# Convolution, two product-key expert layers and differential attention in one forward pass

A Trainium2 kernel in Tile, and a series of changes to it. Each change is traced through the code, then its result is given.

The kernel keeps the hidden state of 272 tokens in `hT` and runs a convolution module, an expert layer, differential attention, a second expert layer and a final norm. Each `peer` call streams 128 `u` blocks: block `b` writes its Gelu result into slot `b` of `act0` (from slot 104 on, `actb`), and each `gbatch` builds the gate matrix of eight tokens, multiplies it into the slots already filled and copies it into eight columns of every later slot. Until block `S0`, the slots of `act0` from `S0` up serve as scratch: `carve` hands out the query, top-16, index and meta-token buffers there. The selection work waits in the list `tasks` and is released by `credit`, which grows per `u` block and is capped at 3.0; within one block the Gelu write comes first, then a query block, then tasks, then `gbatch`. Scratch and activations share one tile, so overlapping accesses take effect in the order of the code; afterwards 128 `v` blocks use the slots, which are read in pairs through `split_x` (the first pair already in `u` block 126).

## The inputs

The reference program's inputs, by name, type and shape:

~~~text
x: float32 [1, 256, 1024]
meta_tokens: float32 [16, 1024]
a_norm_g: float32 [1, 1024]
a_pw1_w: float32 [1, 1024, 2048]
a_pw1_b: float32 [1, 2048]
a_dw_w: float32 [1, 31, 1024]
a_dw_b: float32 [1, 1024]
a_ln_g: float32 [1, 1024]
a_ln_b: float32 [1, 1024]
a_pw2_w: float32 [1, 1024, 1024]
a_pw2_b: float32 [1, 1024]
kv_norm_g: float32 [1024]
w_kv: float32 [1024, 2048]
b_norm_g: float32 [1, 1024]
b_wq: float32 [1, 1024, 1024]
b_lambda_q1: float32 [1, 64]
b_lambda_k1: float32 [1, 64]
b_lambda_q2: float32 [1, 64]
b_lambda_k2: float32 [1, 64]
b_subln_g: float32 [1, 128]
b_wo: float32 [1, 1024, 1024]
f_norm_g: float32 [2, 1024]
f_wq: float32 [2, 1024, 2048]
f_subkey1: float32 [2, 128, 128]
f_subkey2: float32 [2, 128, 128]
f_u: float32 [2, 16384, 1024]
f_v: float32 [2, 16384, 1024]
final_norm_g: float32 [1024]
~~~

## The kernel

This version passes the check below.

~~~python
import math
from contextlib import ExitStack
import numpy as np
import concourse.bass as bass
import concourse.tile as tile
from concourse import mybir
F32 = mybir.dt.float32
F32R = mybir.dt.float32r
I32 = mybir.dt.int32
U32 = mybir.dt.uint32
AF = mybir.ActivationFunctionType
ALU = mybir.AluOpType
AX = mybir.AxisListType
P = 128
D = 1024
ND = D // P
M = 16
N = 256
T = M + N
CW = 31
EPS = 1e-6
NEG = -3.0e38
LAM_INIT = 0.8 - 0.6 * math.exp(-0.3)
VECS = ["a_norm", "dw_b", "ln_g", "ln_b", "pw2_b", "kv_norm", "b_norm", "f_norm0", "f_norm1",
        "final_norm", "pw1_ba", "pw1_bg"]
VI = {n: i for i, n in enumerate(VECS)}
C_IDENT, C_IOTA, C_FOLD = 0, 128, 256
C_LOW = 272
C_MASK = C_LOW
C_ROPE = C_MASK + 128
CW_TOT = C_ROPE + 4 * T
PE_TAPS = [13] * 8
LAG = 3
GB = 8
QS = 2
S0 = 50
SE = 126
I0 = 104
def shape_consts():
    c = np.zeros((P, CW_TOT), np.float32)
    c[:, C_IDENT:C_IDENT + P] = np.eye(P, dtype=np.float32)
    c[:, C_IOTA:C_IOTA + P] = np.arange(P, dtype=np.float32)[None]
    for p in range(P):
        c[p, C_FOLD + p % M] = 1.0
    q = np.arange(P)
    c[:, C_MASK:C_MASK + P] = np.where(q[None, :] <= q[:, None], 3.0e38, NEG).astype(np.float32)
    inv = np.float32(500000.0) ** (-np.arange(0, 16, 2, dtype=np.float32) / np.float32(16))
    ang = (np.arange(T, dtype=np.float32)[:, None] * inv[None, :].astype(np.float32)).astype(np.float32)
    cos = np.cos(ang.astype(np.float64)).astype(np.float32)
    sin = np.sin(ang.astype(np.float64)).astype(np.float32)
    ct = np.ones((P, T), np.float32)
    st = np.zeros((P, T), np.float32)
    for comp in range(2):
        for half in range(2):
            b = comp * 64 + half * 8
            ct[b:b + 8] = cos.T
            st[b:b + 8] = sin.T if half else -sin.T
    c[:, C_ROPE:C_ROPE + T] = ct
    c[:, C_ROPE + T:C_ROPE + 2 * T] = st
    c[:, C_ROPE + 2 * T:C_ROPE + 3 * T] = ct * np.float32(0.125)
    c[:, C_ROPE + 3 * T:C_ROPE + 4 * T] = st * np.float32(0.125)
    return c
def build(tc, a, out_ap):
    nc = tc.nc
    V, S, PE, SY, GP = nc.vector, nc.scalar, nc.tensor, nc.sync, nc.gpsimd
    PSUM = bass.MemoryType.PSUM
    root = ExitStack()
    def pool(st, name, bufs, side="left", space=None):
        kw = dict(name=name, bufs=bufs)
        if space is not None:
            kw["space"] = space
        else:
            kw["side"] = side
        return st.enter_context(tc.tile_pool(**kw))
    cp = pool(root, "consts", 1)
    rawp = pool(root, "raw", 3)
    hlp = pool(root, "hl", 5)
    hT = cp.tile([P, ND, T], F32, name="hT")
    vec = cp.tile([P, len(VECS), ND], F32, name="vec")
    SY.dma_start(out=vec, in_=a["vecs"])
    cst = cp.tile([P, C_LOW], F32, name="cst")
    one1 = cp.tile([P, 1], F32, name="one1")
    V.memset(one1, 1.0)
    ones = one1.to_broadcast([P, P])
    ident = cst[:, C_IDENT:C_IDENT + P]
    iota = cst[:, C_IOTA:C_IOTA + P]
    fold = cst[:, C_FOLD:C_FOLD + M]
    def vcol(name, dt):
        return vec[:, VI[name], dt:dt + 1]
    def psum_pool(st, tag):
        return pool(st, "ps" + tag, 1, space=PSUM)
    class PS:
        def __init__(self, st, tag, mm=3, tr=1):
            self.p = psum_pool(st, tag)
            self.n_mm, self.n_tr = mm, tr
        def mm(self):
            return self.p.tile([P, 512], F32, name="mm", bufs=self.n_mm)
        def gg(self):
            return self.p.tile([P, 1024], F32, name="gg", bufs=2)
        def tr(self):
            return self.p.tile([P, 512], F32, name="tr", bufs=self.n_tr)
    H = ND // 2
    scrap = cp.tile([P, 1], F32, name="scrap")
    def preload(func):
        tc.keep_in_program_order(S.activation(scrap, one1, func))
    class Stream:
        def __init__(self, src, n):
            self.src, self.n, self.at, self.ready = src, n, 0, []
        def pull(self):
            raw = rawp.tile([P, ND, P], F32, name="raw")
            SY.dma_start(out=raw, in_=self.src(self.at))
            self.at += 1
            parts = []
            for k in range(2):
                hi = hlp.tile([P, H, P], F32R, name="hi")
                lo = hlp.tile([P, H, P], F32R, name="lo")
                r = raw[:, k * H:(k + 1) * H, :]
                S.activation(hi, r, AF.Copy)
                V.tensor_tensor(out=lo, in0=r, in1=hi.bitcast(F32), op=ALU.subtract)
                parts.append((hi, lo))
            self.ready.append(parts)
        def get(self):
            if not self.ready:
                self.pull()
            return self.ready.pop(0)
        def __iter__(self):
            for b in range(self.n):
                yield b, self.get()
    streams = {"pw1": Stream(lambda j: a["pw1"][j], 16), "pw2": Stream(lambda j: a["pw2"][j], 8),
               "kvq": Stream(lambda j: a["wkvq"][j], 24), "wo": Stream(lambda j: a["wo"][j], 8)}
    for layer in range(2):
        vv = a["fv"][layer].rearrange("(p i) (e c) -> p i e c", i=P, c=P)
        streams["q%d" % layer] = Stream(lambda j, l=layer: a["fwq"][l, j], 16)
        streams["u%d" % layer] = Stream(lambda j, l=layer: a["u"][l, j], P)
        streams["v%d" % layer] = Stream(lambda j, v=vv: v[:, j, :, :], P)
    SY.dma_start(out=hT[:, 0:2, :], in_=a["h0"][:, 0:2, :])
    streams["pw1"].pull()
    for d in range(2, ND, 2):
        SY.dma_start(out=hT[:, d:d + 2, :], in_=a["h0"][:, d:d + 2, :])
    SY.dma_start(out=cst, in_=a["cst"][:, 0:C_LOW])
    def mm24(out, parts, xh, xl, c0, n, halves=(0, 1)):
        for k in halves:
            hi, lo = parts[k]
            for w, x in ((hi, xh), (hi, xl), (lo, xh)):
                for j in range(H):
                    PE.matmul(out, lhsT=w[:, j, :], rhs=x[:, k * H + j, c0:c0 + n],
                              start=(k == 0 and w is hi and x is xh and j == 0),
                              stop=(k == 1 and w is lo and j == H - 1))
    def project_gen(ps, src, xh, xl, c0, ncol, cb):
        st_ = streams[src]
        for b in range(st_.at - len(st_.ready), st_.n):
            parts = st_.get()
            acc = ps.mm()
            mm24(acc[:, :ncol], parts, xh, xl, c0, ncol)
            cb(b, acc)
            yield b
    def project(*args):
        for _ in project_gen(*args):
            pass
    def rsqrt(wk, ps_ap, n, scale, tag="", then=None):
        v = wk.tile([P, n], F32, name="rs_v" + tag)
        s = wk.tile([P, n], F32, name="rs_s" + tag)
        r = wk.tile([P, n], F32, name="rs_r" + tag)
        V.tensor_scalar(out=v, in0=ps_ap, scalar1=scale, scalar2=EPS, op0=ALU.mult, op1=ALU.add)
        S.activation(s, v, AF.Sqrt)
        if then is not None:
            preload(then)
        V.reciprocal(out=r, in_=s)
        V.tensor_tensor(out=s, in0=r, in1=r, op=ALU.mult)
        V.scalar_tensor_tensor(out=s, in0=s, scalar=-0.5, in1=v, op0=ALU.mult, op1=ALU.mult)
        V.scalar_tensor_tensor(out=r, in0=s, scalar=1.5, in1=r, op0=ALU.add, op1=ALU.mult)
        return r
    def pair_squares(wk, src, n):
        out = []
        for d in range(0, ND, 2):
            s0 = wk.tile([P, n], F32, name="sqa", bufs=4)
            s1 = wk.tile([P, n], F32, name="sqb", bufs=2)
            S.activation(s0, src(d), AF.Square)
            S.activation(s1, src(d + 1), AF.Square)
            V.tensor_tensor(out=s0, in0=s0, in1=s1, op=ALU.add)
            out.append(s0)
        return out
    def tok_stat(wk, ps, sq, n, then=None):
        ch = [0, M, M + P] if n == T else [0, P]
        tp = ps.tr()
        for i, x in enumerate(sq):
            for j, c in enumerate(ch):
                PE.matmul(tp[:, j:j + 1], lhsT=x[:, c:c + P], rhs=one1, start=(i == 0 and j == 0),
                          stop=(i == len(sq) - 1), skip_group_check=True)
        return rsqrt(wk, tp[:, 0:len(ch)], len(ch), 1.0 / D, then=then)
    def spread(wk, ps, rt, n):
        ch = [(0, 0, M), (1, M, P), (2, M + P, P)] if n == T else [(0, 0, P), (1, P, P)]
        tp = ps.mm()
        for j, c, w in ch:
            PE.matmul(tp[:, c:c + w], lhsT=rt[0:w, j:j + 1].to_broadcast([w, P]), rhs=ident[0:w, 0:w],
                      start=True, stop=True)
        r = wk.tile([P, n], F32, name="rbc")
        S.activation(r, tp[:, 0:n], AF.Copy)
        return r
    def split_x(src, hi, lo):
        S.activation(hi, src, AF.Copy)
        V.tensor_tensor(out=lo, in0=src, in1=hi.bitcast(F32), op=ALU.subtract)
    def gain_split(gname, xh, xl, c0, n):
        for d in range(ND):
            S.activation(xh[:, d, :], hT[:, d, c0:c0 + n], AF.Copy, scale=vcol(gname, d))
            V.scalar_tensor_tensor(out=xl[:, d, :], in0=hT[:, d, c0:c0 + n], scalar=vcol(gname, d),
                                   in1=xh[:, d, :].bitcast(F32), op0=ALU.mult, op1=ALU.subtract)
    def rms_apply(wk, rstd, gname, xh, xl, c0, n, each=None):
        for d in range(ND):
            t = wk.tile([P, n], F32, name="xn", bufs=2)
            V.scalar_tensor_tensor(out=t, in0=hT[:, d, c0:c0 + n], scalar=vcol(gname, d), in1=rstd,
                                   op0=ALU.mult, op1=ALU.mult)
            split_x(t, xh[:, d, :], xl[:, d, :])
            if each is not None:
                each(d, t)
    def conv():
        st = ExitStack()
        ps = PS(st, "c")
        lp = pool(st, "cl", 1)
        dw = lp.tile([P, ND, CW], F32, name="dw")
        SY.dma_start(out=dw, in_=a["dw"])
        cc = lp.tile([P, ND, T], F32, name="cc")
        xh = lp.tile([P, ND, T], F32R, name="xh")
        xl = lp.tile([P, ND, T], F32R, name="xl")
        wk = pool(st, "cw", 1)
        gain_split("a_norm", xh, xl, 0, T)
        sqs = pair_squares(wk, lambda d: hT[:, d, :], T)
        stat = []
        up = pool(st, "cu", 3)
        dg = pool(st, "cd", 4)
        held = {}
        def cb(b, acc):
            i = b // 2
            if b == 0:
                stat.append(spread(wk, ps, tok_stat(wk, ps, sqs, T, then=AF.Sigmoid), T))
            rstd = stat[0]
            if b % 2 == 0:
                sg = up.tile([P, T], F32, name="sg")
                V.tensor_tensor(out=sg, in0=acc[:, :T], in1=rstd, op=ALU.mult)
                S.activation(sg, sg, AF.Sigmoid, bias=vcol("pw1_bg", i))
                held[i] = sg
                if i == ND - 1:
                    preload(AF.Sqrt)
                return
            u = up.tile([P, CW - 1 + T], F32, name="u", bufs=LAG + 2)
            V.memset(u[:, 0:CW - 1], 0.0)
            V.tensor_tensor(out=u[:, CW - 1:], in0=acc[:, :T], in1=rstd, op=ALU.mult)
            V.scalar_tensor_tensor(out=u[:, CW - 1:], in0=u[:, CW - 1:], scalar=vcol("pw1_ba", i),
                                   in1=held.pop(i), op0=ALU.add, op1=ALU.mult)
            us[i] = u
            if i >= LAG:
                tap_chain([i - LAG])
        def tap_chain(tiles):
            cps = {}
            for i in tiles:
                cps[i] = ps.gg()
                taps = PE_TAPS[i]
                for k in range(taps):
                    g = dg.tile([P, P], F32, name="dg")
                    S.activation(g, ident, AF.Copy, scale=dw[:, i, k:k + 1])
                    PE.matmul(cps[i][:, :T], lhsT=g, rhs=us[i][:, k:k + T], start=(k == 0), stop=(k == taps - 1))
            for k in range(CW):
                for i in tiles:
                    y = cc[:, i, :]
                    if k < PE_TAPS[i]:
                        continue
                    x = us[i][:, k:k + T]
                    if k == PE_TAPS[i]:
                        V.tensor_scalar(out=y, in0=x, scalar1=dw[:, i, k:k + 1], scalar2=vcol("dw_b", i),
                                        op0=ALU.mult, op1=ALU.add)
                    else:
                        V.scalar_tensor_tensor(out=y, in0=x, scalar=dw[:, i, k:k + 1], in1=y,
                                               op0=ALU.mult, op1=ALU.add)
            for i in tiles:
                V.tensor_tensor(out=cc[:, i, :], in0=cps[i][:, :T], in1=cc[:, i, :], op=ALU.add)
        us = {}
        project(ps, "pw1", xh, xl, 0, T, cb)
        for i in range(ND - LAG, ND - 2):
            tap_chain([i])
        tap_chain([ND - 2, ND - 1])
        streams["pw2"].pull()
        mean = ps.mm()
        for d in range(ND):
            PE.matmul(mean[:, :T], lhsT=ones, rhs=cc[:, d, :], start=(d == 0), stop=(d == ND - 1))
        mu = wk.tile([P, T], F32, name="mu")
        V.tensor_scalar(out=mu, in0=mean[:, :T], scalar1=1.0 / D, scalar2=None, op0=ALU.mult)
        def centred(d):
            V.tensor_tensor(out=cc[:, d, :], in0=cc[:, d, :], in1=mu, op=ALU.subtract)
            return cc[:, d, :]
        rs = spread(wk, ps, tok_stat(wk, ps, pair_squares(wk, centred, T), T, then=AF.Silu), T)
        yh = lp.tile([P, ND, T], F32R, name="yh")
        yl = lp.tile([P, ND, T], F32R, name="yl")
        for d in range(ND):
            t = wk.tile([P, T], F32, name="xn", bufs=2)
            V.tensor_tensor(out=t, in0=cc[:, d, :], in1=rs, op=ALU.mult)
            S.activation(t, t, AF.Silu, scale=vcol("ln_g", d), bias=vcol("ln_b", d))
            split_x(t, yh[:, d, :], yl[:, d, :])
        def cb2(b, acc):
            V.scalar_tensor_tensor(out=hT[:, b, :], in0=acc[:, :T], scalar=vcol("pw2_b", b),
                                   in1=hT[:, b, :], op0=ALU.add, op1=ALU.add)
        project(ps, "pw2", yh, yl, 0, T, cb2)
        streams["q0"].pull()
        st.close()
    def top16(src, vals, idx, scr):
        V.max(out=vals[:, 0:8], in_=src)
        V.max_index(out=idx[:, 0:8], in_max=vals[:, 0:8], in_values=src)
        V.match_replace(out=scr, in_to_replace=vals[:, 0:8], in_values=src, imm_value=NEG)
        V.max(out=vals[:, 8:16], in_=scr)
        V.max_index(out=idx[:, 8:16], in_max=vals[:, 8:16], in_values=scr)
    def peer(layer):
        meta = layer == 0
        ncol = T if meta else N
        c0 = T - ncol
        off = ncol - N
        gname = "f_norm%d" % layer
        st = ExitStack()
        stp = ExitStack()
        sts = ExitStack()
        ps = PS(stp, "p%d" % layer)
        act0 = pool(st, "act%d" % layer, 1).tile([P, I0, N], F32, name="act")
        if meta:
            mp = pool(st, "meta", 1, "right")
            xrep = mp.tile([P, D], F32, name="xrep")
            eidx = mp.tile([P, M], I32, name="eidx")
            mgate = mp.tile([P, M], F32, name="mgate")
            mdot = mp.tile([P, M], F32, name="mdot")
        w0 = pool(st, "w0%d" % layer, 1, "right")
        wh0 = w0.tile([P, 2, N], F32R, name="wh0")
        wl0 = w0.tile([P, 2, N], F32R, name="wl0")
        stq = ExitStack()
        qp = pool(stq, "hg%d" % layer, 1)
        gh = qp.tile([P, ND, ncol], F32R, name="gh")
        gl = qp.tile([P, ND, ncol], F32R, name="gl")
        xp = pool(sts, "xn%d" % layer, 1, "right")
        xh = xp.tile([P, ND, ncol], F32R, name="xh")
        xl = xp.tile([P, ND, ncol], F32R, name="xl")
        gp = pool(sts, "g%d" % layer, 1, "right")
        SL = gp.tile([P, 3, N], F32, name="SL")
        flat = act0.rearrange("p i t -> p (i t)")
        pos = [S0 * N]
        def shaped(ap, shape):
            if len(shape) == 1:
                return ap
            names = "abcd"[:len(shape)]
            return ap.rearrange("p (%s) -> p %s" % (" ".join(names), " ".join(names)),
                                **{n_: s_ for n_, s_ in zip(names, shape)})
        def carve(*shape):
            n = int(np.prod(shape))
            ap = flat[:, pos[0]:pos[0] + n]
            pos[0] += n
            assert pos[0] <= I0 * N
            return shaped(ap, shape)
        class Carver:
            def __init__(self):
                self.rings = {}
            def tile(self, shape, dt, name, bufs=1):
                r = self.rings.setdefault(name, [[], 0])
                if len(r[0]) < bufs:
                    r[0].append(carve(*shape[1:]))
                    return r[0][-1]
                r[1] += 1
                return r[0][(r[1] - 1) % bufs]
        wk = Carver()
        norm0 = pos[0]
        for _ in range(2):
            wk.tile([P, ncol], F32, name="xn", bufs=2)
        gain_split(gname, gh, gl, c0, ncol)
        acc0 = ps.mm()
        sqs = pair_squares(wk, lambda d: hT[:, d, c0:], ncol)
        mm24(acc0[:, :ncol], streams["q%d" % layer].get(), gh, gl, 0, ncol)
        rt = tok_stat(wk, ps, sqs, ncol)
        rstd = spread(wk, ps, rt, ncol)
        norm1 = pos[0]
        rtok = carve(2)
        xps = ps.gg() if meta else None
        def each(d, t):
            rep = wk.tile([P, 8, M], F32, name="rep", bufs=2)
            V.tensor_copy(rep, t[:, 0:M].unsqueeze(1).to_broadcast([P, 8, M]))
            PE.transpose(xps[:, d * P:(d + 1) * P], rep.rearrange("p a b -> p (a b)"), ident)
        def normalize():
            V.tensor_copy(rtok, rt[:, 1:3] if meta else rt[:, 0:2])
            rms_apply(wk, rstd, gname, xh, xl, c0, ncol, each if meta else None)
            if meta:
                S.activation(xrep[:, 0:512], xps[:, 0:512], AF.Copy)
                S.activation(xrep[:, 512:1024], xps[:, 512:1024], AF.Copy)
                rep = wk.tile([P, 8, M], F32, name="rep", bufs=2)[0:M]
                V.tensor_copy(rep, ident[0:M, 0:M].unsqueeze(1).to_broadcast([M, 8, M]))
                tp = ps.tr()
                PE.matmul(tp[:, 0:1], lhsT=rep.rearrange("p a b -> p (a b)"), rhs=rt[0:M, 0:1],
                          start=True, stop=True)
                V.tensor_copy(mrt, tp[:, 0:1])
        sk = carve(2, P)
        SY.dma_start(out=sk, in_=a["sk"][layer])
        vals = carve(2, 2, 8, M)
        idxu = carve(2, 2, 8, M).bitcast(U32)
        idxf = carve(2, 2, 8, M)
        ts = carve(2, 8, M)
        posu = carve(2, 8, M).bitcast(U32)
        if meta:
            mrt = carve(1)
            zz = carve(2, 8, P)
            GP.memset(zz, 0.0)
            mvals = carve(2, 1, M)
            midxu = carve(2, 1, M).bitcast(U32)
            midxf = carve(2, 1, M)
            mts = carve(1, M)
            mposu = carve(1, M).bitcast(U32)
        def cand_top(v1, v2, t_out, p_out):
            cand = wk.tile([P, M, M], F32, name="cand", bufs=2)
            scr = wk.tile([P, M * M], F32, name="scr2", bufs=2)
            V.tensor_tensor(out=cand, in0=v1.unsqueeze(2).to_broadcast([P, M, M]),
                            in1=v2.unsqueeze(1).to_broadcast([P, M, M]), op=ALU.add)
            top16(cand.rearrange("p a b -> p (a b)"), t_out, p_out, scr)
        tasks = []
        def cbq(b, acc):
            h, half = b // 2, b % 2
            q = wk.tile([P, ncol], F32, name="qsb", bufs=2)
            S.activation(q, acc[:, :ncol], AF.Copy)
            if meta:
                S.activation(zz[:, half, h, h * M:(h + 1) * M], acc[:, 0:M], AF.Copy)
            sc = ps.gg()
            for t in range(2):
                PE.matmul(sc[:, t * P:(t + 1) * P], lhsT=q[:, off + t * P:off + (t + 1) * P],
                          rhs=sk[:, half, :], start=True, stop=True)
            for t in range(2):
                scr = wk.tile([P, P], F32, name="scr", bufs=2)
                top16(sc[:, t * P:(t + 1) * P], vals[:, t, half, h, :], idxu[:, t, half, h, :], scr)
            if half == 1:
                for t in range(2):
                    tasks.append((2.0, lambda t=t, h=h: cand_top(vals[:, t, 0, h, :], vals[:, t, 1, h, :],
                                                                 ts[:, t, h, :], posu[:, t, h, :])))
        def resolve_half(half, nh, posu_, idxf_, ev, name):
            ns = nh * M
            if name == "d":
                assert norm1 - norm0 >= ns * M
                oh = shaped(flat[:, norm0:norm0 + ns * M], (ns, M))
            else:
                oh = wk.tile([P, ns, M], F32, name="oh" + name)
            oh4 = oh.rearrange("p (h k) r -> p h k r", h=nh)
            def first():
                ru = wk.tile([P, ns], F32, name="ru" + name, bufs=2).bitcast(U32)
                pu = posu_.rearrange("p a b -> p (a b)")
                if half == 0:
                    V.tensor_scalar(out=ru, in0=pu, scalar1=4, scalar2=None, op0=ALU.logical_shift_right)
                else:
                    V.tensor_scalar(out=ru, in0=pu, scalar1=15, scalar2=None, op0=ALU.bitwise_and)
                rf = wk.tile([P, ns], F32, name="rf" + name, bufs=2)
                V.tensor_copy(rf, ru)
                V.tensor_tensor(out=oh, in0=rf.unsqueeze(2).to_broadcast([P, ns, M]),
                                in1=iota[:, 0:M].unsqueeze(1).to_broadcast([P, ns, M]), op=ALU.is_equal)
            def second():
                V.tensor_tensor(out=oh4, in0=oh4,
                                in1=idxf_[:, half].unsqueeze(2).to_broadcast([P, nh, M, M]), op=ALU.mult)
            def third():
                V.tensor_reduce(out=ev, in_=oh, axis=AX.X, op=ALU.add)
            return [(2.5, first), (2.2, second), (2.2, third)]
        def gates(nh, ts_, dl, rt, name):
            V.tensor_tensor(out=dl, in0=ts_, in1=ts_[:, :, 0:1].to_broadcast([P, nh, M]), op=ALU.subtract)
            S.activation(dl, dl, AF.Exp, scale=rt)
            sm = wk.tile([P, nh], F32, name="sm" + name, bufs=2)
            V.tensor_reduce(out=sm, in_=dl, axis=AX.X, op=ALU.add)
            V.reciprocal(out=sm, in_=sm)
            V.tensor_tensor(out=dl, in0=dl, in1=sm.unsqueeze(2).to_broadcast([P, nh, M]), op=ALU.mult)
        def select_tasks():
            ev = carve(2, 3, 8 * M)
            dl = [ev[:, t, 2, :].rearrange("p (h k) -> p h k", h=8) for t in range(2)]
            def to_slots(t):
                tp = ps.tr()
                for i in range(3):
                    PE.transpose(tp[:, i * P:(i + 1) * P], ev[:, t, i, :], ident)
                S.activation(SL[:, :, t * P:(t + 1) * P],
                             tp[:, 0:3 * P].rearrange("p (i t) -> p i t", i=3), AF.Copy)
            r = [(0.4, lambda: V.tensor_copy(idxf, idxu))]
            for t in range(2):
                r.append((0.8, lambda t=t: gates(8, ts[:, t], dl[t], rtok[:, t:t + 1], "d")))
                for half in range(2):
                    r.extend(resolve_half(half, 8, posu[:, t], idxf[:, t], ev[:, t, half, :], "d"))
                r.append((0.1, lambda t=t: to_slots(t)))
            return r
        def meta_tasks():
            ev = carve(3, M)
            def lists(half):
                mps = ps.tr()
                for h in range(8):
                    PE.matmul(mps[:, 0:P], lhsT=zz[:, half, h, :], rhs=sk[:, half, :],
                              start=(h == 0), stop=(h == 7))
                scr = wk.tile([P, P], F32, name="scr", bufs=2)
                top16(mps[:, 0:P], mvals[:, half, 0, :], midxu[:, half, 0, :], scr)
            def cands():
                cand_top(mvals[:, 0, 0, :], mvals[:, 1, 0, :], mts[:, 0, :], mposu[:, 0, :])
                V.tensor_copy(midxf, midxu)
            def rest():
                gates(1, mts, mgate.unsqueeze(1), mrt, "m")
                for half in range(2):
                    for _, f in resolve_half(half, 1, mposu, midxf, ev[:, half, :], "m"):
                        f()
                V.scalar_tensor_tensor(out=ev[:, 2, :], in0=ev[:, 0, :], scalar=128.0, in1=ev[:, 1, :],
                                       op0=ALU.mult, op1=ALU.add)
                V.tensor_copy(eidx, ev[:, 2, :])
            return [(1.2, lambda: lists(0)), (1.2, lambda: lists(1)), (2.2, cands), (2.8, rest)]
        NB = N // GB
        due = [S0 + (i * (SE - S0)) // NB for i in range(NB)]
        acts = [act0]
        def pieces(lo, hi):
            r = []
            if lo < min(hi, I0):
                r.append((acts[0][:, lo:min(hi, I0)], lo, min(hi, I0)))
            if max(lo, I0) < hi:
                r.append((acts[1][:, max(lo, I0) - I0:hi - I0], max(lo, I0), hi))
            return r
        def gbatch(i, cur):
            t0 = i * GB
            gps = ps.gg()
            for s in range(GB // 4):
                A = gp.tile([P, 4, P], F32, name="A", bufs=2)
                B = gp.tile([P, 4, P], F32, name="B", bufs=2)
                ts0 = t0 + 4 * s
                io = iota.unsqueeze(1).to_broadcast([P, 4, P])
                V.tensor_tensor(out=A, in0=io, in1=SL[:, 0, ts0:ts0 + 4].unsqueeze(2).to_broadcast([P, 4, P]),
                                op=ALU.is_equal)
                V.tensor_tensor(out=B, in0=io, in1=SL[:, 1, ts0:ts0 + 4].unsqueeze(2).to_broadcast([P, 4, P]),
                                op=ALU.is_equal)
                for j in range(4):
                    S.activation(A[:, j, :], A[:, j, :], AF.Copy, scale=SL[:, 2, ts0 + j:ts0 + j + 1])
                for j in range(4):
                    c = (4 * s + j) * P
                    PE.matmul(gps[:, c:c + P], lhsT=A[:, j, :], rhs=B[:, j, :], start=True, stop=True)
            gv = gps.rearrange("p (t i) -> p i t", i=P)
            for ap, lo, hi in pieces(0, cur):
                sl = ap[:, :, t0:t0 + GB]
                V.tensor_tensor(out=sl, in0=gv[:, lo:hi, :], in1=sl, op=ALU.mult)
            for ap, lo, hi in pieces(cur, P):
                S.activation(ap[:, :, t0:t0 + GB], gv[:, lo:hi, :], AF.Copy)
        nxt = [0]
        credit = 0.0
        qgen = project_gen(ps, "q%d" % layer, gh, gl, 0, ncol, cbq)
        cbq(0, acc0)
        next(qgen)
        normalize()
        for _ in range(2):
            next(qgen)
        for b, parts in streams["u%d" % layer]:
            acc = ps.mm()
            mm24(acc[:, :N], parts, xh, xl, off, N)
            tau = nxt[0] * GB
            (slot, _, _), = pieces(b, b + 1)
            slot = slot[:, 0]
            if tau > 0:
                tmp = gp.tile([P, N], F32, name="ge")
                S.activation(tmp[:, 0:tau], acc[:, 0:tau], AF.Gelu)
                V.tensor_tensor(out=slot[:, 0:tau], in0=slot[:, 0:tau], in1=tmp[:, 0:tau], op=ALU.mult)
            if tau < N:
                S.activation(slot[:, tau:N], acc[:, tau:N], AF.Gelu)
            if b % QS == QS - 1 and b < 12 * QS:
                next(qgen)
                if b == 12 * QS - 1:
                    assert next(qgen, None) is None
                    stq.close()
                    acts.append(pool(st, "actb%d" % layer, 1).tile([P, P - I0, N], F32, name="actb"))
                    tasks.extend(select_tasks())
                    if meta:
                        tasks.extend(meta_tasks())
            credit = min(credit + 1.8, 3.0)
            while tasks and credit >= tasks[0][0]:
                credit -= tasks[0][0]
                tasks.pop(0)[1]()
            while nxt[0] < NB and due[nxt[0]] <= b:
                assert not tasks and len(acts) == 2
                gbatch(nxt[0], b + 1)
                nxt[0] += 1
            if b == P - 2:
                streams["v%d" % layer].pull()
                split_x(acts[0][:, 0:2], wh0, wl0)
        assert nxt[0] == NB and not tasks
        sts.close()
        stp.close()
        stv = ExitStack()
        vps = pool(stv, "psv%d" % layer, 1, space=PSUM)
        banks = [vps.tile([P, 512], F32, name="o%d" % d) for d in range(ND)]
        accs = [banks[(d + 3) % ND] for d in range(ND)]
        wp = pool(stv, "w%d" % layer, 2, "right")
        if meta:
            rp = pool(stv, "rows", 3, "right")
            macc = rp.tile([P, D], F32, name="macc", bufs=1)
            urows = a["fu"]
            vrows = a["fv"][0]
        rows = {}
        def gather(k):
            r = rp.tile([P, D], F32, name="row")
            GP.indirect_dma_start(out=r, out_offset=None, in_=urows if k < M else vrows,
                                  in_offset=bass.IndirectOffsetOnAxis(ap=eidx[:, k % M:k % M + 1], axis=0))
            rows[k] = r
        def consume(k):
            r = rows.pop(k)
            if k < M:
                i = V.scalar_tensor_tensor(out=r, in0=r, scalar=1.0, in1=xrep, op0=ALU.mult, op1=ALU.mult,
                                           accum_out=mdot[:, k:k + 1])
                tc.keep_in_program_order(i)
                if k == M - 1:
                    S.activation(mdot, mdot, AF.Gelu)
                    preload(AF.Sqrt)
                    V.tensor_tensor(out=mgate, in0=mgate, in1=mdot, op=ALU.mult)
            elif k == M:
                V.tensor_scalar(out=macc, in0=r, scalar1=mgate[:, 0:1], scalar2=None, op0=ALU.mult)
            else:
                i = V.scalar_tensor_tensor(out=macc, in0=r, scalar=mgate[:, k - M:k - M + 1], in1=macc,
                                           op0=ALU.mult, op1=ALU.add)
                tc.keep_in_program_order(i)
        preload(AF.Sqrt)
        wh = wl = None
        for b, parts in streams["v%d" % layer]:
            k = b % 2
            if b == 0:
                wh, wl = wh0, wl0
            elif k == 0:
                wh = wp.tile([P, 2, N], F32R, name="wh")
                wl = wp.tile([P, 2, N], F32R, name="wl")
                (ap, _, _), = pieces(b, b + 2)
                split_x(ap, wh, wl)
            for d in range(ND):
                hi, lo = parts[d // H]
                for i, (w, x) in enumerate(((hi, wh), (hi, wl), (lo, wh))):
                    PE.matmul(accs[d][:, M:T], lhsT=w[:, d % H, :], rhs=x[:, k, :],
                              start=(b == 0 and i == 0), stop=(b == P - 1 and i == 2))
            if meta and b % 3 == 2:
                k = b // 3
                if 2 <= k < 2 * M + 2:
                    consume(k - 2)
                if k < 2 * M:
                    gather(k)
                if k == 2 * M + 3:
                    for d in range(ND):
                        PE.matmul(accs[d][:, 0:M], lhsT=macc[:, d * P:(d + 1) * P], rhs=fold,
                                  start=False, stop=False, skip_group_check=True)
        if layer == 0:
            streams["kvq"].pull()
        for d in range(ND):
            V.tensor_tensor(out=hT[:, d, c0:T], in0=accs[d][:, c0:T], in1=hT[:, d, c0:T], op=ALU.add)
        stv.close()
        st.close()
    def attention():
        st = ExitStack()
        ps = PS(st, "a", mm=2, tr=2)
        ps.gg()
        lp = pool(st, "al", 1)
        acst = lp.tile([P, CW_TOT - C_LOW], F32, name="acst")
        SY.dma_start(out=acst, in_=a["cst"][:, C_LOW:CW_TOT])
        mask = acst[:, C_MASK - C_LOW:C_MASK - C_LOW + P]
        rope = acst[:, C_ROPE - C_LOW:].rearrange("p (a t) -> p a t", a=4)
        lamv = lp.tile([64, 4], F32, name="lamv")
        SY.dma_start(out=lamv, in_=a["lam"])
        subg = lp.tile([P, 1], F32, name="subg")
        SY.dma_start(out=subg, in_=a["subg"])
        wk = pool(st, "aw", 2)
        xh = lp.tile([P, ND, T], F32R, name="kh")
        xl = lp.tile([P, ND, T], F32R, name="kl")
        bh = lp.tile([P, ND, N], F32R, name="bh")
        bl = lp.tile([P, ND, N], F32R, name="bl")
        gain_split("kv_norm", xh, xl, 0, T)
        acc0 = ps.mm()
        sqs = pair_squares(wk, lambda d: hT[:, d, :], T)
        mm24(acc0[:, :T], streams["kvq"].get(), xh, xl, 0, T)
        rtok = tok_stat(lp, ps, sqs, T)
        rstd = spread(lp, ps, rtok, T)
        for i in range(2):
            V.tensor_tensor(out=rope[:, i, :], in0=rope[:, i, :], in1=rstd, op=ALU.mult)
        for i in range(2, 4):
            V.tensor_tensor(out=rope[:, i, M:T], in0=rope[:, i, M:T], in1=rstd[:, M:T], op=ALU.mult)
        gain_split("b_norm", bh, bl, M, N)
        lpr = lp.tile([64, 2], F32, name="lpr")
        lv = lamv.rearrange("p (a b) -> p a b", b=2)
        V.tensor_tensor(out=lpr, in0=lv[:, :, 0], in1=lv[:, :, 1], op=ALU.mult)
        lps = ps.tr()
        PE.matmul(lps[:, 0:2], lhsT=one1[0:64, :].to_broadcast([64, P]), rhs=lpr, start=True, stop=True)
        lam = lp.tile([P, 2], F32, name="lamx")
        S.activation(lam, lps[:, 0:2], AF.Exp)
        V.scalar_tensor_tensor(out=lam[:, 0:1], in0=lam[:, 0:1], scalar=LAM_INIT, in1=lam[:, 1:2],
                               op0=ALU.add, op1=ALU.subtract)
        V.tensor_scalar(out=subg, in0=subg, scalar1=1.0 - LAM_INIT, scalar2=None, op0=ALU.mult)
        oh = lp.tile([P, 8, N], F32R, name="oh")
        ol = lp.tile([P, 8, N], F32R, name="ol")
        osb = lp.tile([P, 8, 2, P], F32, name="osb")
        ss = lp.tile([P, 8, 2], F32, name="ss")
        swap = list(range(8, 16)) + list(range(8)) + list(range(16, 32))
        def rotate(acc, n, ct, st_, out):
            t = wk.tile([P, n], F32, name="rt%d" % n)
            r = wk.tile([P, n], F32, name="rr%d" % n)
            V.stream_shuffle(out=t, in_=acc[:, :n], mask=swap)
            V.tensor_tensor(out=r, in0=acc[:, :n], in1=ct, op=ALU.mult)
            V.tensor_tensor(out=t, in0=t, in1=st_, op=ALU.mult)
            V.tensor_tensor(out=out, in0=r, in1=t, op=ALU.add)
        def values(acc, h):
            vt = wk.tile([P, T], F32, name="vt")
            S.activation(vt, acc[:, :T], AF.Copy)
            vc = [wk.tile([M, P], F32, name="vc0", bufs=3), wk.tile([P, P], F32, name="vc1", bufs=3),
                  wk.tile([P, P], F32, name="vc2", bufs=3)]
            tp = ps.tr()
            PE.transpose(tp[:, 0:P], vt[:, M:M + P], ident)
            PE.transpose(tp[:, P:2 * P], vt[:, M + P:T], ident)
            PE.transpose(tp[0:M, 2 * P:3 * P], vt[:, 0:M], ident)
            S.activation(vc[1], tp[:, 0:P], AF.Copy, scale=rtok[:, 1:2])
            S.activation(vc[2], tp[:, P:2 * P], AF.Copy, scale=rtok[:, 2:3])
            S.activation(vc[0], tp[0:M, 2 * P:3 * P], AF.Copy, scale=rtok[0:M, 0:1])
            return vc
        def attend(h, kT, qT):
            ats = []
            for t in range(2):
                nk = M + (t + 1) * P
                sc = ps.gg()
                e = wk.tile([P, 2, T], F32, name="e%d" % t)
                sm = wk.tile([P, 2], F32, name="sm%d" % t)
                mx = wk.tile([P, 2], F32, name="mx%d" % t)
                scv = sc.rearrange("p (c n) -> p c n", c=2)
                for c in range(2):
                    PE.matmul(scv[:, c, 0:nk], lhsT=qT[c * 64:(c + 1) * 64, t * P:(t + 1) * P],
                              rhs=kT[c * 64:(c + 1) * 64, 0:nk], start=True, stop=True)
                dg = scv[:, :, nk - P:nk]
                V.tensor_tensor(out=dg, in0=dg, in1=mask.unsqueeze(1).to_broadcast([P, 2, P]), op=ALU.min)
                V.tensor_reduce(out=mx, in_=scv[:, :, 0:nk], axis=AX.X, op=ALU.max)
                V.tensor_scalar(out=mx, in0=mx, scalar1=-1.0, scalar2=None, op0=ALU.mult)
                for c in range(2):
                    S.activation(e[:, c, 0:nk], scv[:, c, 0:nk], AF.Exp, bias=mx[:, c:c + 1],
                                 accum_out=sm[:, c:c + 1])
                V.reciprocal(out=sm, in_=sm)
                V.tensor_tensor(out=sm[:, 1:2], in0=sm[:, 1:2], in1=lam[:, 0:1], op=ALU.mult)
                V.tensor_scalar(out=e[:, 1, 0:nk], in0=e[:, 1, 0:nk], scalar1=sm[:, 1:2], scalar2=None,
                                op0=ALU.mult)
                V.scalar_tensor_tensor(out=e[:, 0, 0:nk], in0=e[:, 0, 0:nk], scalar=sm[:, 0:1],
                                       in1=e[:, 1, 0:nk], op0=ALU.mult, op1=ALU.subtract)
                tp = ps.tr()
                at = wk.tile([P, 3, P], F32, name="at%d" % t)
                for i in range(t + 1):
                    PE.transpose(tp[:, i * P:(i + 1) * P], e[:, 0, M + i * P:M + (i + 1) * P], ident)
                PE.transpose(tp[0:M, 2 * P:3 * P], e[:, 0, 0:M], ident)
                S.activation(at[:, 0:t + 1, :], tp[:, 0:(t + 1) * P].rearrange("p (i q) -> p i q", q=P), AF.Copy)
                S.activation(at[0:M, 2, :], tp[0:M, 2 * P:3 * P], AF.Copy)
                ats.append(at)
            return ats
        def mix(h, ats, vc):
            for t, at in enumerate(ats):
                po = ps.tr()
                for i in range(t + 1):
                    PE.matmul(po[:, 0:P], lhsT=at[:, i, :], rhs=vc[1 + i], start=(i == 0), stop=False)
                PE.matmul(po[:, 0:P], lhsT=at[0:M, 2, :], rhs=vc[0], start=False, stop=True)
                S.activation(osb[:, h, t, :], po[:, 0:P], AF.Copy)
                sq = wk.tile([P, P], F32, name="osq")
                S.activation(sq, po[:, 0:P], AF.Square, accum_out=ss[:, h, t:t + 1])
        def subln(h0, n):
            r = rsqrt(wk, ss[:, h0:h0 + n, :].rearrange("p a b -> p (a b)"), 2 * n, 1.0 / P, tag="o")
            for h in range(h0, h0 + n):
                tp = ps.tr()
                for t in range(2):
                    j = 2 * (h - h0) + t
                    V.tensor_scalar(out=osb[:, h, t, :], in0=osb[:, h, t, :], scalar1=r[:, j:j + 1], scalar2=None,
                                    op0=ALU.mult)
                    PE.transpose(tp[:, t * P:(t + 1) * P], osb[:, h, t, :], ident)
                S.activation(oh[:, h, :], tp[:, 0:N], AF.Copy, scale=subg)
                V.scalar_tensor_tensor(out=ol[:, h, :], in0=tp[:, 0:N], scalar=subg,
                                       in1=oh[:, h, :].bitcast(F32), op0=ALU.mult, op1=ALU.subtract)
        for b in range(24):
            h, kind = b // 3, b % 3
            if b == 0:
                acc = acc0
            else:
                parts = streams["kvq"].get()
                acc = ps.mm()
                if kind == 1:
                    mm24(acc[:, :N], parts, bh, bl, 0, N)
                else:
                    mm24(acc[:, :T], parts, xh, xl, 0, T)
            if kind == 0:
                kT = wk.tile([P, T], F32, name="kT", bufs=3)
                rotate(acc, T, rope[:, 0, :], rope[:, 1, :], kT)
            elif kind == 1:
                qT = wk.tile([P, N], F32, name="qT", bufs=3)
                rotate(acc, N, rope[:, 2, M:T], rope[:, 3, M:T], qT)
                ats = attend(h, kT, qT)
            else:
                vc = values(acc, h)
                if h == 7:
                    preload(AF.Sqrt)
                mix(h, ats, vc)
                if h == 4:
                    subln(0, 4)
        early = []
        for b in range(2):
            parts = streams["wo"].get()
            acc = ps.mm()
            mm24(acc[:, :N], parts, oh, ol, 0, N, (0,))
            early.append((acc, parts))
        subln(4, 4)
        def cbo(b, acc):
            V.tensor_tensor(out=hT[:, b, M:T], in0=acc[:, :N], in1=hT[:, b, M:T], op=ALU.add)
        for b, (acc, parts) in enumerate(early):
            mm24(acc[:, :N], parts, oh, ol, 0, N, (1,))
            cbo(b, acc)
        project(ps, "wo", oh, ol, 0, N, cbo)
        streams["q1"].pull()
        st.close()
    def final():
        st = ExitStack()
        ps = PS(st, "f")
        wk = pool(st, "fw", 1)
        res = wk.tile([P, ND, N], F32, name="res")
        rstd = spread(wk, ps, tok_stat(wk, ps, pair_squares(wk, lambda d: hT[:, d, M:], N), N), N)
        for d in range(ND):
            V.scalar_tensor_tensor(out=res[:, d, :], in0=hT[:, d, M:T], scalar=vcol("final_norm", d),
                                   in1=rstd, op0=ALU.mult, op1=ALU.mult)
            if d % 2 == 1:
                SY.dma_start(out=out_ap[:, d - 1:d + 1, :], in_=res[:, d - 1:d + 1, :])
        st.close()
    conv()
    peer(0)
    attention()
    peer(1)
    final()
    root.close()
def pack_blocks(w):
    return w.reshape(ND, P, -1, P).transpose(2, 1, 0, 3)
def pcols(v):
    return v.reshape(-1, P).T
def pack_inputs(i):
    i = {k: np.asarray(v) for k, v in i.items()}
    h0 = np.concatenate([i["meta_tokens"], i["x"][0]], axis=0).T.reshape(ND, P, T).transpose(1, 0, 2)
    b1 = i["a_pw1_b"][0]
    vecs = [i["a_norm_g"][0], i["a_dw_b"][0], i["a_ln_g"][0], i["a_ln_b"][0], i["a_pw2_b"][0],
            i["kv_norm_g"], i["b_norm_g"][0], i["f_norm_g"][0], i["f_norm_g"][1], i["final_norm_g"],
            b1[:D], b1[D:]]
    pw1 = i["a_pw1_w"][0]
    pw1 = np.stack([pw1[:, D:].reshape(D, ND, P), pw1[:, :D].reshape(D, ND, P)], axis=2).reshape(D, 2 * D)
    wkv = i["w_kv"]
    u = i["f_u"].reshape(2, P, P, ND, P).transpose(0, 2, 4, 3, 1)
    sk = np.stack([i["f_subkey1"], i["f_subkey2"]], axis=1).transpose(0, 3, 1, 2)
    r = {
        "cst": shape_consts(),
        "h0": h0,
        "vecs": np.stack([pcols(v) for v in vecs], axis=1),
        "dw": i["a_dw_w"][0].reshape(CW, ND, P).transpose(2, 1, 0),
        "pw1": pack_blocks(pw1),
        "pw2": pack_blocks(i["a_pw2_w"][0]),
        "wkvq": np.stack([pack_blocks(wkv[:, :D]), pack_blocks(i["b_wq"][0]), pack_blocks(wkv[:, D:])],
                         axis=1).reshape(3 * ND, P, ND, P),
        "wo": pack_blocks(i["b_wo"][0]),
        "fwq": np.stack([pack_blocks(i["f_wq"][l]) for l in range(2)]),
        "sk": sk,
        "u": u,
        "fu": i["f_u"][0],
        "fv": i["f_v"],
        "lam": np.stack([i["b_lambda_q1"][0], i["b_lambda_k1"][0], i["b_lambda_q2"][0],
                         i["b_lambda_k2"][0]], axis=1),
        "subg": i["b_subln_g"][0].reshape(P, 1),
    }
    return {k: np.ascontiguousarray(v) for k, v in r.items()}
def kernel(**inputs):
    import concourse.bacc as bacc
    from concourse.bass_utils import run_bass_kernel_spmd
    arrays = pack_inputs(inputs)
    nc = bacc.Bacc("TRN2", target_bir_lowering=False, num_devices=1)
    a = {n: nc.dram_tensor("in_" + n, v.shape, mybir.dt.from_np(v.dtype), kind="ExternalInput").ap()
         for n, v in arrays.items()}
    out = nc.dram_tensor("out_0_dram", (P, ND, N), F32, kind="ExternalOutput").ap()
    with tile.TileContext(nc) as tc:
        build(tc, a, out)
    r = run_bass_kernel_spmd(nc, [{"in_" + n: v for n, v in arrays.items()}], core_ids=[0])
    got = r.results[0]["out_0_dram"]
    return np.ascontiguousarray(got.transpose(2, 1, 0).reshape(1, N, D))
~~~

## The check

Each version is built for the chip and then run in the instruction-level simulator with its race detector on. The run must end, and the outputs must be finite and agree with the reference within bounds. A version can fail by a data race (a PSUM bank conflict among them), a semaphore race, a deadlock, NaN or inf, wrong values, a read of memory that it has not written, or a refusal by the build. The simulator fills memory that was never written with NaN and refuses most reads of bytes that still belong to an earlier tile. Tile gives a tile its slot at its first write; tiles of one tag take their slots in the order in which the code first writes them, while other ready work may be reordered; a deadlock over slots is found when the kernel is built.

## Change 1, to the kernel above

~~~diff
--- before.py
+++ after.py
@@ -33,7 +33,7 @@
 LAG = 3
 GB = 8
 QS = 2
-S0 = 50
+S0 = 58
 SE = 126
 I0 = 104
 def shape_consts():
@@ -560,12 +560,11 @@
                     tasks.extend(select_tasks())
                     if meta:
                         tasks.extend(meta_tasks())
-            credit = min(credit + 1.8, 3.0)
+            credit = min(credit + 1.4, 3.0)
             while tasks and credit >= tasks[0][0]:
                 credit -= tasks[0][0]
                 tasks.pop(0)[1]()
             while nxt[0] < NB and due[nxt[0]] <= b:
-                assert not tasks and len(acts) == 2
                 gbatch(nxt[0], b + 1)
                 nxt[0] += 1
             if b == P - 2:
~~~

The change moves `S0` from 50 to 58, lowers the credit added per `u` block from 1.8 to 1.4, and deletes the assertion ahead of `gbatch`. Two things are to be checked: whether everything `carve` hands out from `S0 * N` ends by `I0 * N`, and whether `tasks` is empty before block 58 writes its slot and the first `gbatch` writes the later slots.

`flat` counts 256 words per slot, so `pos` starts at 58 × 256 = 14848. Layer 0 carves most: 6940 words through `mposu`, 9836 through the second `ev`, and 10685 after the last buffers of `rest`. 14848 + 10685 = 25533 stays below `I0 * N` = 26624, so the assertion in `carve` holds.

The last query block comes in block 23 and leaves one `cand_top` of cost 2.0, followed by 29.8 of `select_tasks` and, in layer 0, 7.4 of `meta_tasks`. Under the cap of 3.0 a piece of cost 2.2 leaves 0.8, and 1.4 more falls just short of 2.2 in double precision, so two such pieces in a row lie two blocks apart. `to_slots` runs in blocks 37 and 49, `lists` in 50 and 51, `cands` in 52 and `rest` in 54.

Block 58 is the first to write a carved slot, and `due[0]` is 58. The queue is empty by then in both layers, and `acts` has held two entries since block 23.

Verdict: it passes the check.

Result: the version passed the check.

## Change 2, on top of change 1

~~~diff
--- before.py
+++ after.py
@@ -33,7 +33,7 @@
 LAG = 3
 GB = 8
 QS = 2
-S0 = 58
+S0 = 50
 SE = 126
 I0 = 104
 def shape_consts():
~~~

The change moves `S0` from 58 back to 50, leaving the credit step at 1.4 and the assertion ahead of `gbatch` absent. Two things are to be checked: whether the carved `mts` and `mposu` keep their values until `rest` in `meta_tasks` has read them, and whether `to_slots` has filled the columns of `SL` that each `gbatch` reads.

`mts` starts 6908 words past `S0 * N`, in slots 76 and 77, and `mposu` fills columns 12 to 27 of slot 77. At 1.4 per block `cands` runs in block 52 and `rest` in block 54. The `gbatch` of block 52 comes between them and overwrites columns 8 to 15: four words of `mts` and four of `mposu` are lost. These become wrong but finite numbers. `to_slots` runs in blocks 37 and 49, so `SL` is filled in time.

What makes values nonfinite is the scratch of `lists(1)`. Its `scr` spans column 172 of slot 78 to column 43 of slot 79. Block 50's `gbatch` has already copied columns 0 to 7 when `lists(1)` runs in block 51, and `match_replace` puts `NEG`, -3.0e38, over eight of 128 keys in every partition. Keys 84 to 91 lie on those columns of slot 79, and no later `gbatch` rewrites them.

Block 79 multiplies `slot[:, 0:tau]` by Gelu. Above 1.134 the product leaves the float32 range, and `split_x(ap, wh, wl)` reads -inf from slots 78 and 79.

Verdict: it produces NaN or inf.

Result: the version produced NaN or inf.

~~~text
NonfiniteError: act_1669 has 28 nonfinite elements, 0.042724609375%
~~~

## Change 3, on top of change 1

~~~diff
--- before.py
+++ after.py
@@ -32,7 +32,7 @@
 PE_TAPS = [13] * 8
 LAG = 3
 GB = 8
-QS = 2
+QS = 3
 S0 = 58
 SE = 126
 I0 = 104
~~~

The change raises `QS` from 2 to 3, so the query blocks inside the `u` loop come every third block and `select_tasks` is queued at block 35. Two things are to be checked: whether `to_slots` has written the columns of `SL` that each `gbatch` reads, and whether every carved buffer is read for the last time before `gbatch` or a `Gelu` result overwrites it.

`select_tasks` joins the queue in block 35, so at 1.4 `to_slots` runs in blocks 49 and 61. Tokens 128 and up are first read by the batch due in block 92, so every column of `SL` is written before use.

Its contents rest on `oh`, which starts at `norm0` and covers slots 58 to 65. For the last half `first` runs in block 57, `second` in 59 and `third` in 61, while block 58 writes Gelu into slot 58 and its `gbatch` copies into slots 59 to 65. The indices summed by `third` are wrong, but finite.

The infinity comes from `lists(1)` in block 63. Its `scr` runs from column 172 of slot 86 to column 43 of slot 87, and the batches of blocks 58, 60 and 62 have already done columns 0 to 23. `match_replace` leaves `NEG`, -3.0e38, on eight of 128 keys per partition; keys 84 to 107 lie on those columns of slot 87. Block 87 multiplies them by Gelu, anything above 1.134 overflows, and `split_x(ap, wh, wl)` reads -inf from slots 86 and 87.

Verdict: it produces NaN or inf.

Result: the version produced NaN or inf.

~~~text
NonfiniteError: act_1669 has 76 nonfinite elements, 0.115966796875%
~~~

## Change 4, to the kernel above

~~~diff
--- before.py
+++ after.py
@@ -32,8 +32,8 @@
 PE_TAPS = [13] * 8
 LAG = 3
 GB = 8
-QS = 2
-S0 = 50
+QS = 3
+S0 = 61
 SE = 126
 I0 = 104
 def shape_consts():
~~~

The change raises `QS` from 2 to 3 and `S0` from 50 to 61, spacing the query blocks wider and starting the `gbatch` calls later. Two things are to be checked: whether `tasks`, extended at block 35, is empty when the first `gbatch` comes due at block 61, and whether all that `carve` hands out fits between `S0 * N` and `I0 * N`.

Twelve calls of `next(qgen)` now fall in blocks 2, 5, up to 35, and block 35 satisfies `b == 12 * QS - 1`. By then `credit` stands at the cap of 3.0; the block runs one `cand_top` and leaves another ahead of 29.8 of `select_tasks` and, in layer 0, 7.4 of `meta_tasks`.

At 1.8 per block `to_slots` runs in blocks 45 and 54, `lists` in 55 and 56, `cands` in 57 and `rest` in 59. Layer 1 has no meta work and ends in block 54. `due[0]` is 61, and block 61 is also the first to write a carved slot. `assert not tasks and len(acts) == 2` therefore holds, as `acts` got its second entry in block 35.

`pos` starts at 61 × 256 = 15616. Layer 0 carves 10685 words in all: 6940 through `mposu`, 2080 for the query, `rep`, `cand` and scratch rings, 816 for the two `ev` buffers and 849 in the selection tasks. The sum 26301 is below `I0 * N` = 26624, with 323 words to spare.

Verdict: it passes the check.

Result: the version passed the check.

## Change 5, on top of change 4

~~~diff
--- before.py
+++ after.py
@@ -560,12 +560,11 @@
                     tasks.extend(select_tasks())
                     if meta:
                         tasks.extend(meta_tasks())
-            credit = min(credit + 1.8, 3.0)
+            credit = min(credit + 1.4, 3.0)
             while tasks and credit >= tasks[0][0]:
                 credit -= tasks[0][0]
                 tasks.pop(0)[1]()
             while nxt[0] < NB and due[nxt[0]] <= b:
-                assert not tasks and len(acts) == 2
                 gbatch(nxt[0], b + 1)
                 nxt[0] += 1
             if b == P - 2:
~~~

The change lowers the credit added per `u` block from 1.8 to 1.4 and deletes the assertion ahead of `gbatch`. Two things are to be checked: whether `SL` holds the slots of both token halves before the `gbatch` calls that read them, and whether `cands` and `rest` finish with `mts` and `mposu` before `gbatch` writes the slots of `act0` that hold them.

With `select_tasks` queued in block 35, a step of 1.4 puts `to_slots` in blocks 49 and 61, ahead of block 93, where tokens 128 and up are first read. In block 61, however, Gelu writes slot 61, where `oh` begins, before `third` sums it. Head 0 of those tokens gets wrong, finite indices.

`cands` runs in block 64 and `rest` in 66, with batches due in 61, 63 and 65. `mts` ends at column 11 of slot 88 and stays whole. Block 65 overwrites columns 16 to 23, which hold eight words of `mposu`; that yields wrong row numbers, again finite.

The nonfinite values start at `lists(1)` in block 63, ahead of that block's `gbatch` but after block 61's copied columns 0 to 7. Its `scr` spans column 172 of slot 89 to column 43 of slot 90. `match_replace` leaves `NEG`, -3.0e38, on eight of 128 keys per partition, and keys 84 to 91 lie on columns 0 to 7 of slot 90. Block 90 multiplies them by Gelu; above 1.134 they overflow, and `split_x(ap, wh, wl)` reads -inf from slots 90 and 91.

Verdict: it produces NaN or inf.

Result: the version produced NaN or inf.

~~~text
NonfiniteError: act_1669 has 30 nonfinite elements, 0.0457763671875%
~~~
